# A change to a kernel

A Trainium2 kernel in Tile. Each change is traced through the code before it is run; then its result is given, and at the end why.

## The inputs

From the reference program:

~~~python
D_MODEL = 1024
BATCH = 1
SEQ = 512
DEPTH = 2
HEAD_DIM = 64
RET_HEADS = 4
DSA_HEADS = 4
DIL_HEADS = 8
RET_W = RET_HEADS * HEAD_DIM
DSA_W = DSA_HEADS * HEAD_DIM
DIL_W = DIL_HEADS * HEAD_DIM
D_MIX = RET_W + DSA_W + DIL_W
RET_CHUNK = 128
RET_ROPE_BASE = 10000.0
KV_LATENT = 128
IDX_HEADS = 8
IDX_DIM = 64
TOPK_MAX = 256
QUERY_BLOCK = 128
DIL_PATTERNS = ((128, 1), (512, 4), (2048, 16))
D_FF = 4 * D_MODEL
NORM_EPS = 1e-6
RET_COLS = 4 * RET_W
DSA_SIZES = (DSA_W, KV_LATENT, IDX_HEADS * IDX_DIM, IDX_DIM, IDX_HEADS)
DSA_COLS = sum(DSA_SIZES)
DIL_COLS = 3 * DIL_W
N_IN = RET_COLS + DSA_COLS + DIL_COLS
CHUNK = 64
Q_BLOCK = 128
FOX_HEADS = 8
FOX_HEAD_DIM = 64
FOX_WIDTH = FOX_HEADS * FOX_HEAD_DIM
POOL_WINDOWS = (2, 4, 8, 16)
POOL_GROUPS = len(POOL_WINDOWS)
POOL_WIDTH = D_MODEL - FOX_WIDTH
POOL_GROUP_DIM = POOL_WIDTH // POOL_GROUPS
EVEN_IN_WIDTH = 3 * FOX_WIDTH + FOX_HEADS + POOL_WIDTH
LRU_WIDTH = D_MODEL
LRU_HEADS = 4
CONV_WIDTH = 4
def setup_inputs(seed=0):
    out = dict(first_inputs(seed))
    for name, value in second_inputs(seed + 1).items():
        if name != "x":
            out[name + "_2"] = value
    return out
def setup_inputs(seed=0):
    import zlib
    import numpy as np
    out = dict(_drawn_inputs(seed))
    spreads = {}
    factors = {'ret_norm_w': 5.451,
     'dsa_kv_norm_w': 8.0,
     'od_conv_b_2': 3.669,
     'od_b_a_2': 56.383,
     'od_b_x_2': 23.049}
    for name, (base, spread) in spreads.items():
        noise = np.random.default_rng([zlib.crc32(name.encode()), seed]).standard_normal(out[name].shape)
        drawn = base * np.exp(spread * noise) if base else spread * noise
        out[name] = jnp.asarray(drawn.astype(out[name].dtype))
    for name, factor in factors.items():
        out[name] = (out[name] * factor).astype(out[name].dtype)
    return out
~~~

## The kernel

This version passes the check below. Parts that the changes do not touch are left out, as marked.

~~~python
import numpy as np
from contextlib import contextmanager
import concourse.bass as bass
import concourse.tile as tile
from concourse import mybir
from concourse._compat import with_exitstack
F = mybir.dt.float32
R = mybir.dt.float32r
B = mybir.dt.bfloat16
AF = mybir.ActivationFunctionType
OP = mybir.AluOpType
AX = mybir.AxisListType
S = 512
NB = 4
EPS = 1e-6
BIG = 1e30
TAKEN = -2e30
QOFF = [0, 128, 384, 768]
SOFF = [0, 512, 1024, 896]
TGROUPS = [[0], [1, 3], [2]]
_C = {}
_n = 0
# ... lines 23 to 25 left out
NCONST = _n
_V = {}
# ... lines 28 to 33 left out
NVEC = _n
def host_constants():
# ... lines 36 to 38 left out
    def put(name, v):
        o, w = _C[name]
        out[:, o:o + w] = v
    put("ident", np.eye(128))
    d = p + 384 - c
    mult = ((d >= 0) & (d <= 128)).astype(np.float64) + ((d >= 0) & (d % 4 == 0)) + ((d >= 0) & (d % 16 == 0))
    put("nlc", np.where(mult > 0, -np.log(np.maximum(mult, 1.0)), BIG))
    put("causal", np.where(d >= 0, 0.0, BIG))
    half = 32
    inv = np.float32(10000.0) ** (-np.arange(half, dtype=np.float32) / np.float32(half))
    ang = (np.arange(S, dtype=np.float32)[:, None] * inv.astype(np.float32)[None, :]).astype(np.float32)
    cos, sin = np.cos(ang).T, np.sin(ang).T
# ... lines 51 to 61 left out
    rc = np.zeros((128, 4, 16))
    for g, w in enumerate((2, 4, 8, 16)):
        rc[:, g, :] = 1.0 / np.minimum(np.arange(1, 17), w)
    put("rcount", rc.reshape(128, 64))
    return out, np.stack(tables).astype(np.float32), np.stack(decay).astype(np.float32)
def host_arrays(inp):
    g = {k: np.asarray(v) for k, v in inp.items()}
    out = {}
    def fm(w):
        k, n = w.shape
        return np.ascontiguousarray(
            w.reshape(k // 128, 128, n // 128, 128).transpose(2, 1, 0, 3).reshape(n // 128, 128, k))
    def tm(w):
        n = w.shape[1]
        return np.ascontiguousarray(w.reshape(2, 4, 128, n).transpose(0, 2, 1, 3).reshape(2, 128, 4 * n))
    def halves(w):
        return np.ascontiguousarray(
            w.reshape(2, 4, 128, 4, 2, 128).transpose(0, 3, 2, 4, 1, 5).reshape(2, 4, 128, 1024))
    out["x"] = np.ascontiguousarray(g["x"][0].T)
    out["const"], out["tables"], out["decay"] = host_constants()
    def feat(v):
        return v.reshape(-1, 128).T
    vec = np.zeros((128, NVEC), np.float32)
    def put(name, v):
        o, w = _V[name]
        vec[:, o:o + w] = v
    put("attn_norm", feat(g["attn_norm_w"]))
    put("mlp_norm", feat(g["mlp_norm_w"]))
    put("final_norm", feat(g["final_norm_w"]))
    put("ret_norm", feat(g["ret_norm_w"]))
    put("kv_norm", feat(g["dsa_kv_norm_w"]))
    for n in ("mix_pre", "mix_post", "ffn_pre", "ffn_post"):
        put(n, feat(g[n + "_g_2"]))
    put("pool_scale", feat(g["ev_pool_scale_2"]))
    put("conv_w", feat(g["od_conv_w_2"]))
    put("conv_b", feat(g["od_conv_b_2"]))
    put("b_a", feat(g["od_b_a_2"]))
    put("b_x", feat(g["od_b_x_2"]))
    put("lam", feat(g["od_lam_2"]))
    put("b_f", np.broadcast_to(np.tile(g["ev_b_f_2"].reshape(-1), 4)[None], (128, 32)))
    out["vec"] = vec
    w = g["w_in"]
    o = [0, 256, 512, 768, 1024, 1280, 1408, 1920, 1984, 1992, 2504, 3016, 3528]
    (rq, rk, rv, rg, dq, ckv, qi, ki, wi, lq, lk, lv) = [w[:, :, a:b] for a, b in zip(o[:-1], o[1:])]
    fmcols = np.concatenate([ki, ki, qi, ckv, dq, rq, rk, rg, lq, lk], axis=2)
    out["w1fm"] = np.stack([fm(fmcols[l]) for l in range(2)])
    rvw = np.concatenate([rv, wi], axis=2)
    out["w1ret"] = np.stack([tm(rvw[l]) for l in range(2)])
    out["w1dil"] = np.stack([np.stack([tm(lv[l][:, :256]), tm(lv[l][:, 256:])]) for l in range(2)])
    out["w1kv"] = np.concatenate([g["dsa_w_uk"], g["dsa_w_uv"]], axis=2)
    wo = g["w_out"]
    out["w1out"] = np.stack([fm(np.concatenate([wo[l, :256], wo[l, 512:]])) for l in range(2)])
    out["w1dsa"] = np.stack([fm(wo[l, 256:512]).reshape(2, 4, 128, 256).transpose(0, 2, 1, 3).reshape(2, 128, 1024)
                             for l in range(2)])
    out["w1up"] = np.stack([fm(g["w_up"][l]) for l in range(2)])
    out["w1down"] = np.stack([np.stack([fm(g["w_down"][l][1024 * i:1024 * i + 1024]) for i in range(4)])
                              for l in range(2)])
    e = g["ev_w_in_2"][0]
    q, k, v, f, u = e[:, :512], e[:, 512:1024], e[:, 1024:1536], e[:, 1536:1544], e[:, 1544:]
    out["evfm"] = fm(np.concatenate([q, k, u], axis=1))
    out["evv0"] = tm(np.concatenate([v[:, :256], f], axis=1))
    out["evv1"] = tm(v[:, 256:])
    out["evpool"] = np.ascontiguousarray(g["ev_pool_w_2"][0].transpose(1, 0, 2).reshape(128, 512))
    out["evout"] = halves(g["ev_w_out_2"][0])
    out["gate"] = np.stack([fm(g["ffn_w_gate_2"][l]) for l in range(2)])
    out["up"] = np.stack([fm(g["ffn_w_up_2"][l]) for l in range(2)])
    dn = g["ffn_w_down_2"]
    out["down012"] = np.stack([np.stack([fm(dn[l][768 * i:768 * i + 768]) for i in range(3)]) for l in range(2)])
    out["down3"] = np.stack([fm(dn[l][2304:]) for l in range(2)])
    out["odin"] = fm(g["od_w_in_2"][0])
    wa = g["od_w_a_2"][0].reshape(4, 2, 128, 2, 128).transpose(0, 2, 3, 1, 4).reshape(4, 128, 512)
    wx = g["od_w_x_2"][0].reshape(4, 2, 128, 2, 128).transpose(0, 2, 3, 1, 4).reshape(4, 128, 512)
    out["odgate"] = np.ascontiguousarray(np.concatenate([wa, wx], axis=2))
    out["odout"] = fm(g["od_w_out_2"][0])
    return out
class Net:
    def __init__(self, ctx, tc, I, out):
        self.tc, self.nc, self.I, self.out = tc, tc.nc, I, out
        nc = self.nc
        P = lambda name, bufs: ctx.enter_context(tc.tile_pool(name=name, bufs=bufs))
        PS = lambda name, bufs: ctx.enter_context(tc.tile_pool(name=name, bufs=bufs, space=bass.MemoryType.PSUM))
        self.cp = P("const", 1)
        self.wp = P("weights", 3)
        self.xp = P("normed", 8)
        self.tp = P("temps", 4)
        self.sp = P("small", 4)
        self.mm_ps = PS("mm", 4)
        self.st_ps = PS("st", 3)
        self.av_ps = PS("av", 1)
        self.uid = 0
        self.bg = None
        self.later = []
        self.const = self.cp.tile([128, NCONST], F, name="const_sb")
        self.vec = self.cp.tile([128, NVEC], F, name="vec_sb")
        self.x = [self.cp.tile([128, S], F, name=f"x{c}") for c in range(8)]
        nc.scalar.dma_start(self.vec, I["vec"])
        self.identb = self.cp.tile([128, 128], B, name="identb")
        nc.vector.memset(self.identb, 0.0)
        zero = self.cp.tile([128, 128], R, name="zero")
        nc.vector.memset(zero.bitcast(F), 0.0)
        self.keep_warm(14, of=zero)
        self.early = [self.wp.tile([128, 1056], F, tag="raw", name=self.name("raw")) for _ in range(3)]
        for c in range(8):
            nc.sync.dma_start(self.x[c], I["x"][c * 128:(c + 1) * 128, :])
            if c in (0, 3):
                cols = slice(c // 3 * 512, c // 3 * 512 + 512)
                for i, raw in enumerate(self.early):
                    nc.sync.dma_start(raw[:, cols], I["w1fm"][0, i, :, cols])
        nc.sync.dma_start(self.const, I["const"])
        self.ones2 = self.cp.tile([128, 2], F, name="ones2")
        nc.vector.memset(self.ones2, 1.0)
        self.mhalf = self.cp.tile([128, 8], F, name="mhalf")
        nc.vector.memset(self.mhalf, -0.5)
        self.ident = self.c("ident")
        nc.vector.tensor_copy(self.identb, self.ident)
    def c(self, name, a=0, b=None):
        o, w = _C[name]
        return self.const[:, o + a:o + (w if b is None else b)]
    def v(self, name, a, b=None):
        o, _ = _V[name]
        return self.vec[:, o + a:o + (a + 1 if b is None else b)]
    def name(self, s):
        self.uid += 1
        return f"{s}_{self.uid}"
    @contextmanager
    def phase(self, **bufs):
        with self.tc.tile_pool(name=self.name("phase"), bufs=1, reuse_waits="tile") as pool:
            self.pool, self.bufs = pool, bufs
            yield
    def get(self, tag, width, dt=F):
        return self.pool.tile([128, width], dt, tag=tag, name=self.name(tag), bufs=self.bufs[tag])
    def act(self):
        t = self.get("act", 2 * S, R)
        return t[:, :S], t[:, S:]
    def normed(self):
        t = self.xp.tile([128, 2 * S], R, tag="xg", name=self.name("xg"))
        return t[:, :S], t[:, S:]
    def temp(self, tag="t", bufs=None, width=S):
        kw = {} if bufs is None else {"bufs": bufs}
        return self.tp.tile([128, width], F, tag=tag, name=self.name(tag), **kw)
    def small(self, w=4, tag="s", bufs=None):
        kw = {} if bufs is None else {"bufs": bufs}
        if w > 4:
            return self.pool.tile([128, w], F, tag=f"{tag}{w}", name=self.name(tag), bufs=bufs or 2)
        return self.sp.tile([128, w], F, tag=f"{tag}{w}", name=self.name(tag), **kw)
    def mm_tile(self):
        return self.mm_ps.tile([128, S], F, tag="mm", name=self.name("mm"))
    def st_tile(self):
        return self.st_ps.tile([128, S], F, tag="st", name=self.name("st"))
    def av_tile(self):
        return self.av_ps.tile([128, S], F, tag="av", name=self.name("av"))
    def load(self, src, width):
        raw = self.wp.tile([128, 1056], F, tag="raw", name=self.name("raw"))
        self.nc.sync.dma_start(raw[:, :width], src)
        return raw
    def weights(self, src, width, low=None):
        nc = self.nc
        step = width // 2 if self.early else width
        raw = self.early.pop(0) if self.early else self.load(src, width)
        hi = self.wp.tile([128, 1056], R, tag="whi", name=self.name("whi"))
        lo = self.wp.tile([128, 1056], R, tag="wlo", name=self.name("wlo"))
        for a in range(0, width, step):
            sl = slice(a, a + step)
            nc.scalar.activation(hi[:, sl], raw[:, sl], AF.Copy)
            (low or nc.gpsimd).tensor_sub(lo[:, sl], raw[:, sl], hi[:, sl].bitcast(F))
        return hi, lo
    def split(self, t, low=None, to=None):
        nc = self.nc
        hi, lo = to or self.act()
        nc.scalar.activation(hi, t, AF.Copy)
        (low or nc.vector).tensor_sub(lo, t, hi.bitcast(F))
        return hi, lo
    def stacked(self, t, low=None):
        nc = self.nc
        ab = self.act()
        for h, s in enumerate(ab):
            own, other = slice(64 * h, 64 * h + 64), slice(64 - 64 * h, 128 - 64 * h)
            nc.scalar.activation(s[own], t[own], AF.Copy)
            (low or nc.vector).tensor_sub(s[other], t[own], s[own].bitcast(F))
        return ab
    def doubled(self, t, low=None):
        nc = self.nc
        ab, lo = self.act(), [self.get("lo", S, R) for _ in range(2)]
        for h, s in enumerate(ab):
            own, other = slice(64 * h, 64 * h + 64), slice(64 - 64 * h, 128 - 64 * h)
            nc.gpsimd.memset(lo[h][other].bitcast(F), 0.0)
            nc.scalar.activation(s[own], t[own], AF.Copy)
            nc.scalar.activation(s[other], t[own], AF.Copy)
            (low or nc.vector).tensor_sub(lo[h][own], t[own], s[own].bitcast(F))
        return ab, lo
    def head_product(self, ps, hh, stacked, rows, doubled, cols, last=True):
        mm = self.nc.tensor.matmul
        a, (b, lo) = stacked[hh], doubled
        mm(ps, a[:, rows], b[hh][:, cols], start=True, stop=False, skip_group_check=True)
        self.last_mm = mm(ps, a[:, rows], lo[hh][:, cols], start=False, stop=last, skip_group_check=True)
    def split_scaled(self, x, g, to=None):
        nc = self.nc
        hi, lo = to or self.act()
        nc.scalar.activation(hi, x, AF.Copy, scale=g)
        self.last_low = nc.vector.scalar_tensor_tensor(lo, x, g, hi.bitcast(F), op0=OP.mult, op1=OP.subtract)
        return hi, lo
    def mm3(self, ps, w, a, first, last):
        mm = self.nc.tensor.matmul
        mm(ps, w[0], a[0], start=first, stop=False, skip_group_check=True)
        mm(ps, w[0], a[1], start=False, stop=False, skip_group_check=True)
        self.last_mm = mm(ps, w[1], a[0], start=False, stop=last, skip_group_check=True)
    def fm_tile(self, w, acts, off=0):
        return self.fm_tiles([(w, off)], acts)[0]
    def fm_tiles(self, ws, acts):
        ps = [self.mm_tile() for _ in ws]
        n = len(acts)
        together = max(n - 2, 0)
        order = [(k, i) for k in range(together) for i in range(len(ws))]
        order += [(k, i) for i in range(len(ws)) for k in range(together, n)]
        for k, i in order:
            w, off = ws[i]
            sl = slice(off + k * 128, off + (k + 1) * 128)
            self.mm3(ps[i], (w[0][:, sl], w[1][:, sl]), acts[k], k == 0, k == n - 1)
            if i == len(ws) - 1 and k in (1, 4, 7):
                self.tick()
        self.catch_up()
        return ps
    def catch_up(self):
        for f in self.later:
            f()
        self.later = []
    def token_sums(self, x, g):
        nc, out = self.nc, []
        for k in range(4):
            b = [self.temp() for _ in range(2)]
            for i in range(2):
                nc.scalar.activation(b[i], x[k + 4 * i], AF.Copy, scale=g(k + 4 * i))
            (b11, b12), (b21, b22) = [(t[:, :256], t[:, 256:]) for t in b]
            f = self.get("sum", 2 * S)
            t1, t2, t3, t4 = [f[:, 256 * i:256 * i + 256] for i in range(4)]
            nc.gpsimd.tensor_sub(t1, b12, b11)
            nc.gpsimd.tensor_sub(t2, b22, t1)
            nc.gpsimd.tensor_sub(t3, b22, b12)
            nc.gpsimd.tensor_sub(t4, b21, t2)
            t = self.get("tok", 4 * S, R)
            hi, lo = t[:, :2 * S], t[:, 2 * S:]
            nc.scalar.activation(hi, f, AF.Copy)
            nc.vector.tensor_sub(lo, f, hi.bitcast(F))
            out.append((hi, lo))
        return out
    def pair_weights(self, src):
        nc = self.nc
        r0, r1 = (self.load(a, 1024) for a in src)
        (a11, a12), (a21, a22) = [(r[:, :S], r[:, S:2 * S]) for r in (r0, r1)]
        def parts(t, width, tags):
            pool = self.wp if tags[0] == "whi" else self.pool
            kw = {} if tags[0] == "whi" else {"bufs": self.bufs[tags[0]]}
            w = 1056 if tags[0] == "whi" else 1024
            hi, lo = (pool.tile([128, w], R, tag=tag, name=self.name(tag), **kw) for tag in tags)
            nc.scalar.activation(hi[:, :width], t, AF.Copy)
            nc.vector.tensor_sub(lo[:, :width], t, hi[:, :width].bitcast(F))
            return hi, lo
        a1 = parts(r0[:, :1024], 1024, ("whi", "wlo"))
        p, q = self.get("sum", 2 * S), self.get("sum", 2 * S)
        s1, s2, s3, s4 = p[:, :S], p[:, S:], q[:, :S], q[:, S:]
        nc.gpsimd.tensor_add(s1, a21, a22)
        nc.gpsimd.tensor_sub(s2, s1, a11)
        s12 = parts(p, 1024, ("shi", "slo"))
        nc.gpsimd.tensor_sub(s3, a11, a21)
        nc.gpsimd.tensor_sub(s4, a12, s2)
        s34 = parts(q, 1024, ("shi", "slo"))
        a2 = parts(a22, 512, ("whi", "wlo"))
        return a1, s12, s34, a2
    def seven(self, src, xg, tok, post):
        nc = self.nc
        a1, s12, s34, a2 = self.pair_weights(src)
        half = (slice(0, 256), slice(256, 512))
        def plain(j, i):
            return lambda k: tuple(part[:, half[i]] for part in xg[4 * j + k])
        def summed(i):
            return lambda k: tuple(part[:, 256 * i:256 * i + 256] for part in tok[k])
        def product(ps, w, j, b, first):
            for k in range(4):
                sl = slice(512 * j + 128 * k, 512 * j + 128 * k + 128)
                self.mm3(ps, (w[0][:, sl], w[1][:, sl]), b(k), first and k == 0, k == 3)
        p1, p2, p3 = (t[:, :256] for t in (self.mm_tile(), self.mm_tile(), self.st_tile()))
        r = self.get("r", 768)
        r1, r2, r3 = (r[:, 256 * i:256 * i + 256] for i in range(3))
        product(p1, a1, 0, plain(0, 0), True)
        product(p2, s12, 1, summed(1), True)
        product(p3, s12, 0, summed(0), True)
        nc.scalar.activation(r1, p1, AF.Copy)
        nc.vector.tensor_add(r2, p2, r1)
        yield
        t, u = self.temp(), self.temp()
        product(p1, a1, 1, plain(1, 0), False)
        product(p2, s34, 0, summed(2), False)
        nc.scalar.activation(t[:, half[0]], p1, AF.Copy)
        nc.vector.tensor_add(r3, p2, r1)
        nc.vector.tensor_add(u[:, half[1]], p3, r3)
        yield
        product(p2, a2, 0, summed(3), False)
        product(p3, s34, 1, plain(1, 1), False)
        nc.vector.tensor_add(u[:, half[0]], p2, r1)
        nc.vector.tensor_add(t[:, half[1]], p3, r2)
        post(t, u)
        yield
    def tm_half(self, ps, h, src, acts, width, low=None):
        if h == 0:
            ps = [self.mm_tile() for _ in range(NB)]
        w = self.weights(src, 4 * width, low)
        for tb in range(NB):
            ts = slice(tb * 128, (tb + 1) * 128)
            for k in range(4):
                sl = slice(k * width, (k + 1) * width)
                a = acts[4 * h + k]
                self.mm3(ps[tb][:, :width], (a[0][:, ts], a[1][:, ts]), (w[0][:, sl], w[1][:, sl]),
                         h == 0 and k == 0, h == 1 and k == 3)
        return ps
    def tm_tiles(self, srcs, acts, width, low=None):
        ps = self.tm_half(None, 0, srcs[0], acts, width, low)
        return enumerate(self.tm_half(ps, 1, srcs[1], acts, width))
    def tick(self):
        if self.bg is not None:
            next(self.bg, None)
    def after(self, inst, other):
        self.tc.add_manual_dep(inst.ins, other.ins.name, mybir.DependencyInfo(
            mybir.DependencyClass.NoSync, mybir.DependencyReason.DATA), reason="paced")
    def not_before(self, inst):
        self.after(inst, self.last_mm)
    def drain(self):
        if self.bg is not None:
            for _ in self.bg:
                pass
        self.bg = None
    def sumsq(self, chunks, g=None, acc=None, apart=False, eng=None):
        nc = self.nc
        acc = self.temp("acc", 1) if acc is None else acc
        accs = [acc]
        for i, t in enumerate(chunks):
            sq = acc if i == 0 else self.temp()
            if g is None:
                nc.scalar.activation(sq, t, AF.Square)
            else:
                nc.scalar.activation(sq, t, AF.Square, scale=g(i))
            if apart and i == len(chunks) - 1:
                accs.append(sq)
            elif i:
                (eng if eng and i <= 5 else nc.vector).tensor_add(acc, acc, sq)
        return accs
    def mean_sq(self, accs, dim, eps=EPS, warm=False):
        nc = self.nc
        ps = self.av_tile()
        for i, acc in enumerate(accs):
            for tb in range(NB):
                self.stat_mm = nc.tensor.matmul(
                    ps[:, 2 * tb:2 * tb + 2], acc[:, tb * 128:(tb + 1) * 128], self.ones2,
                    start=i == 0 and tb == 0, stop=i == len(accs) - 1, skip_group_check=True)
            if warm:
                self.keep_warm(7, self.stat_mm)
        var = self.small(4, "var")
        nc.vector.tensor_scalar(var, ps[:, 0:8:2], 1.0 / dim, eps, op0=OP.mult, op1=OP.add)
        return var
    def keep_warm(self, n, after=None, of=None):
        ps = self.st_tile()
        for _ in range(n):
            t = self.identb if of is None else of
            mm = self.nc.tensor.matmul(ps, t, t.unsqueeze(1).to_broadcast([128, 4, 128]),
                                       start=True, stop=True, skip_group_check=True)
            if after is not None:
                self.after(mm, after)
    def rsqrt(self, var):
        r = self.small(4, "rstd")
        self.nc.gpsimd.tensor_tensor(r, var, self.mhalf[:, 0:4], op=OP.pow)
        return r
    def spread_psum(self, r):
        nc = self.nc
        ps = self.av_tile()
        parts = [self.sp.tile([128, 4], B, tag=f"part{i}", name=self.name("part")) for i in range(3)]
        rest = self.small(4, "rest")
# ... lines 437 to 439 left out
        nc.vector.tensor_sub(parts[2], rest, parts[1])
        for i, b in enumerate(parts):
            for tb in range(NB):
                self.stat_mm = nc.tensor.matmul(
# ... lines 444 to 446 left out
    def spread(self, r):
        rb = self.temp("rb", 2)
        self.later.append(lambda: self.nc.scalar.activation(rb, self.spread_psum(r), AF.Copy))
        return rb
    def rstd(self, acc, dim):
        r = self.rsqrt(self.mean_sq(acc, dim))
        return r, self.spread(r)
    def values(self, n):
        return [self.get("v", NB * 512, R).rearrange("p (b h d) -> p b h d", b=NB, h=4) for _ in range(n)]
    def pair(self, v, i):
        return v[:, :, 2 * i:2 * i + 2]
    def put_values(self, v, tb, ps, r):
        nc = self.nc
        src = ps[:, 0:256].rearrange("p (h d) -> p h d", h=4)
        hi, lo = v[:, tb, :, 0:64], v[:, tb, :, 64:128]
        nc.scalar.activation(hi, src, AF.Copy, scale=r)
        nc.vector.scalar_tensor_tensor(lo, src, r, hi.bitcast(F), op0=OP.mult, op1=OP.subtract)
    def weighted_values(self, o, hh, pt, v):
        av = self.av_tile()
        mm = self.nc.tensor.matmul
        for sb in range(NB):
            sl = slice(SOFF[sb], SOFF[sb] + S - sb * 128)
            mm(av[:, sb * 128:], v[:, sb, hh], pt[0][:, sl], start=sb == 0, stop=sb == NB - 1,
               skip_group_check=True)
            self.last_mm = mm(av[0:64, sb * 128:], v[:, sb, hh, 0:64], pt[1][:, sl], start=False,
                              stop=sb == NB - 1, skip_group_check=True)
        o = o[64 * hh:64 * hh + 64]
        self.nc.scalar.activation(o, av[64:128], AF.Copy)
        self.nc.vector.tensor_add(o, o, av[0:64])
    def attend(self, pairs, fill):
        nc = self.nc
        got, heads = {}, {}
        def scores(h):
# ... lines 480 to 482 left out
            q, k, v, mask, extra, _ = got[p]
            pr = self.get("pr", 1280)
            mn, sm, rc = self.small(4, "mn"), self.small(4, "sm"), self.small(4, "rc")
            st = None if extra is None else extra(hh)
            for qb in range(NB):
# ... lines 488 to 495 left out
                nc.vector.tensor_tensor_reduce(sl, ps[:, :n], mask(qb), 1.0, 3e38, op0=OP.add, op1=OP.min,
                                               accum_out=mn[:, qb:qb + 1])
                nc.scalar.activation(sl, sl, AF.Exp, scale=-1.0, bias=mn[:, qb:qb + 1],
                                     accum_out=sm[:, qb:qb + 1])
            nc.vector.reciprocal(rc, sm)
            for qb in range(NB):
                sl = pr[:, QOFF[qb]:QOFF[qb] + (qb + 1) * 128]
                (nc.gpsimd if qb < 2 else nc.vector).tensor_scalar(sl, sl, rc[:, qb:qb + 1], None, op0=OP.mult)
            heads[h] = pr
        def transposed(h):
            pr = heads[h]
            ph, pl = self.get("ph", 1280, R), self.get("pl", 1280, R)
            for grp in TGROUPS:
                tr = self.st_tile()
# ... lines 510 to 515 left out
                sl = slice(SOFF[grp[0]], SOFF[grp[0]] + o)
                nc.scalar.activation(ph[:, sl], tr[:, :o], AF.Copy)
                nc.vector.tensor_sub(pl[:, sl], tr[:, :o], ph[:, sl].bitcast(F))
            heads[h] = (ph, pl)
        def weigh(h):
            p, hh = divmod(h, 2)
            if hh == 0:
                heads["o"] = self.get("o", S)
            self.weighted_values(heads["o"], hh, heads.pop(h), got[p][2])
            if hh == 1:
                got.pop(p)[5](heads.pop("o"))
# ... lines 527 to 538 left out
    def hybrid(self, l):
        with self.phase(act=10, lo=4, v=2, o=1, pr=2, ph=2, pl=2, score=1, gt=2):
            self.mixers(l)
        with self.phase(act=10, tok=4, sum=2, shi=3, slo=3, r=2):
            self.mlp(l)
    def mixers(self, l):
        nc, I = self.nc, self.I
        xg, rT, rb = self.pre_norm("attn_norm", l)
        def weights(i, low=None):
            return self.weights(I["w1fm"][l, i], 1024, low)
        def evac(ps, neg=False):
            t = self.temp()
            if neg:
                nc.vector.scalar_tensor_tensor(t, ps, -0.125, rb, op0=OP.mult, op1=OP.mult)
            else:
                nc.vector.tensor_mul(t, ps, rb)
            return t
        def proj(i, neg=False):
            return evac(self.fm_tile(weights(i), xg), neg)
# ... lines 558 to 563 left out
        for tb, ps in self.tm_tiles([I["w1ret"][l, h] for h in range(2)], xg, 264, nc.vector):
            nc.vector.tensor_scalar(wi[:, tb * 8:tb * 8 + 8], ps[:, 256:264], rT[:, tb:tb + 1],
                                    float(8.0 ** -0.5 * 64.0 ** -0.5), op0=OP.mult, op1=OP.mult)
            self.put_values(rv, tb, ps, rT[:, tb:tb + 1])
        score = self.get("score", 1152)
        soff = [None, 0, 256, 640]
        def index_scores(p):
            q = qi.pop(p)
            for hh in range(2):
                h = 2 * p + hh
                for qb in range(1, NB):
# ... lines 575 to 577 left out
                    self.head_product(ps[:, :n], hh, q, qs, ((ki[0], ki[0]), (ki[1], ki[1])), slice(0, n))
                    rl = self.temp()
                    nc.scalar.activation(rl[:, :n], ps[:, :n], AF.Relu)
                    sl = score[:, soff[qb]:soff[qb] + n]
# ... lines 582 to 595 left out
        def top_keys():
            for _ in range(16):
                for qb in range(1, NB):
                    sl = score[:, soff[qb]:soff[qb] + (qb + 1) * 128]
                    m8 = self.small(8, "m8")
                    first = nc.vector.max(m8, sl)
                    nc.vector.match_replace(sl, m8, sl, TAKEN)
                    self.not_before(first)
                    yield
            nc.vector.tensor_scalar(score, score, TAKEN, BIG, op0=OP.not_equal, op1=OP.mult)
            yield
        self.bg = top_keys()
        turn = self.get("pr", 1280)
        cosr, sinr = turn[:, :S], turn[:, S:2 * S]
        for i, t in enumerate((cosr, sinr)):
            self.not_before(nc.gpsimd.dma_start(t, I["tables"][i]))
            nc.gpsimd.tensor_mul(t, t, rb)
        def turned(i):
            ps = self.fm_tile(weights(i), xg)
            t = self.temp()
            for a in range(0, 128, 32):
                b = a ^ 32
                nc.scalar.activation(t[a:a + 32], ps[b:b + 32], AF.Copy)
            return ps, t
        def rotated(ps, t, scale=None):
            a = self.temp()
            nc.vector.scalar_tensor_tensor(a, ps, scale or 1.0, cosr, op0=OP.mult, op1=OP.mult)
            nc.vector.scalar_tensor_tensor(t, t, scale or 1.0, sinr, op0=OP.mult, op1=OP.mult)
            nc.vector.tensor_add(a, a, t)
            return self.stacked(a) if scale else self.doubled(a)
        mixed = {}
        def decayed(p, hh, rq, rk):
            ph, pl = self.get("ph", 1280, R), self.get("pl", 1280, R)
            dec = self.get("pr", 1280)
            nc.gpsimd.dma_start(dec, I["decay"][2 * p + hh])
            for grp in TGROUPS:
                ps = self.st_tile()
                w = 0
                for sb in grp:
# ... lines 635 to 637 left out
                    w += n
                t = self.temp()
                sl = slice(SOFF[grp[0]], SOFF[grp[0]] + w)
                nc.vector.tensor_mul(t[:, :w], ps[:, :w], dec[:, sl])
                self.split(t[:, :w], nc.gpsimd if w < 512 else nc.vector, to=(ph[:, sl], pl[:, sl]))
            return ph, pl
        def group_norm(o):
# ... lines 645 to 650 left out
            nc.vector.tensor_scalar(mu, mu, 1.0 / 64, None, op0=OP.mult)
            oc = self.temp()
            oc8 = oc.rearrange("p (g d) -> p g d", d=64)
            nc.vector.tensor_tensor(oc8, g8, mu.unsqueeze(2).to_broadcast([128, 8, 64]), op=OP.subtract)
            sq = self.temp()
            nc.scalar.activation(sq, oc, AF.Square)
            nc.vector.tensor_reduce(vr, sq.rearrange("p (g d) -> p g d", d=64), axis=AX.X, op=OP.add)
            nc.vector.tensor_scalar(vr, vr, 1.0 / 64, EPS, op0=OP.mult, op1=OP.add)
            nc.gpsimd.tensor_tensor(rs, vr, self.mhalf, op=OP.pow)
            nc.vector.tensor_tensor(oc8, oc8, rs.unsqueeze(2).to_broadcast([128, 8, 64]), op=OP.mult)
            return oc
        def gated(p, oc, gt):
            tr = self.st_tile()
            for tb in range(NB):
                nc.tensor.transpose(tr[:, tb * 128:(tb + 1) * 128], oc[:, tb * 128:(tb + 1) * 128], self.ident)
            nc.vector.scalar_tensor_tensor(gt, tr, self.v("ret_norm", 2 * l + p), gt, op0=OP.mult, op1=OP.mult)
            mixed["ret", p] = self.split(gt)
        def gate(p):
            gt = self.get("gt", S)
            nc.vector.tensor_mul(gt, self.fm_tile(weights(12 + p), xg), rb)
            nc.scalar.activation(gt, gt, AF.Silu)
            return gt
        lv, qk = [], []
        def put_dil_values(half, tiles):
            v = (va, vb)[half]
            for tb, ps in enumerate(tiles):
                self.put_values(v, tb, ps, rT[:, tb:tb + 1])
            lv.extend(self.pair(v, i) for i in range(2))
        def dil_qk(p):
            q = self.stacked(proj(14 + p, neg=True), nc.gpsimd)
            yield
            qk.append((q, self.doubled(proj(18 + p), nc.gpsimd)))
            yield
        tq, tk = turned(8), turned(10)
# ... lines 685 to 691 left out
        d1 = decayed(0, 1, rq, rk)
        o = self.get("o", S)
        self.weighted_values(o, 0, d0, self.pair(rv, 0))
        rk1 = rotated(*tk, 0.125)
# ... lines 696 to 701 left out
        d1 = decayed(1, 1, rq1, rk1)
        o = self.get("o", S)
        self.weighted_values(o, 0, d0, self.pair(rv, 1))
        next(first_qk)
# ... lines 706 to 712 left out
        def latent():
# ... lines 714 to 720 left out
            for p in range(2):
                ps = self.mm_tile()
                sl = slice(p * 128, (p + 1) * 128)
                self.mm3(ps, (wkh[:, sl], wkl[:, sl]), cg, True, True)
                t = self.temp()
                nc.vector.tensor_mul(t, ps, kb)
                dk.append(self.doubled(t))
# ... lines 728 to 753 left out
        def fill():
            next(more, None)
        def dsa_mask(qb):
            if qb == 0:
                return self.c("causal", 384)
            return score[:, soff[qb]:soff[qb] + (qb + 1) * 128]
        def into(*key):
            def put(o):
                mixed[key] = self.split(o)
            return put
        def dsa_pair(p):
            def got():
                self.drain()
                while len(dq) <= p or len(dv) <= p:
                    next(more)
                return dq[p], dk[p], dv[p], dsa_mask, None, into("dsa", p)
            return got
        def dil_pair(p):
            def got():
                while len(qk) <= p or len(lv) <= p:
                    next(more)
                return qk[p][0], qk[p][1], lv[p], lambda qb: self.c("nlc", 384 - 128 * qb), None, into("dil", p)
            return got
        self.attend([dil_pair(p) for p in range(4)] + [dsa_pair(p) for p in range(2)], fill)
        for _ in more:
# ... lines 779 to 785 left out
    def mlp(self, l):
        nc, I, x = self.nc, self.I, self.x
        xg, _, rb = self.pre_norm("mlp_norm", l)
        acts = {}
        def squared(j, ps):
            t = self.temp()
            nc.vector.scalar_tensor_tensor(t, ps, 0.0, rb, op0=OP.max, op1=OP.mult)
            nc.scalar.activation(t, t, AF.Square)
            acts[j] = self.split(t, nc.gpsimd)
        def up(js):
            for j, ps in zip(js, self.fm_tiles([(self.weights(I["w1up"][l, j], 1024, nc.vector), 0) for j in js], xg)):
                squared(j, ps)
        def both(j):
            def post(*tu):
                for i, t in enumerate(tu):
                    nc.vector.scalar_tensor_tensor(t, t, 0.0, rb, op0=OP.max, op1=OP.mult)
                    nc.scalar.activation(t, t, AF.Square)
                    acts[j + i] = self.split(t, nc.gpsimd)
            return self.seven([I["w1up"][l, j + i] for i in range(2)], xg, tok, post)
        def down(g, j):
            ps = self.fm_tile(self.weights(I["w1down"][l, g, j], 1024, nc.vector), [acts[8 * g + k] for k in range(8)])
            nc.vector.tensor_add(x[j], x[j], ps)
        left = []
        def pairs(js):
            for j in js:
                now = both(j)
                next(now)
                finish()
                next(now)
                left.append(now)
        def finish():
            while left:
                next(left.pop())
        up(range(3))
        tok = self.token_sums(x, lambda c: self.v("mlp_norm", 8 * l + c))
        up([3])
        pairs([4, 6])
        for g in range(4):
            if g < 3:
                pairs([8 * g + 8])
            down(g, 0)
            finish()
            for j in range(1, 8):
                down(g, j)
            if g < 2:
                pairs(range(8 * g + 10, 8 * g + 16, 2))
            elif g == 2:
                pairs([26, 28])
                up([30])
                finish()
                up([31])
    def out_half(self, src, acts, into=None):
        nc = self.nc
        for np_ in range(4):
            w = self.weights(src[np_], 1024)
            for j in range(2):
# ... lines 842 to 845 left out
                elif into[n] is None:
                    into[n] = self.get("m", S)
                    nc.scalar.activation(into[n], ps, AF.Copy)
                else:
                    nc.vector.tensor_add(into[n], into[n], ps)
                yield
    def final_norm(self):
# ... lines 853 to 855 left out
        fg = self.cp.tile([128, 8], F, name="fg")
        nc.vector.tensor_mul(fg, fw, g)
        xg = [self.split_scaled(self.x[c], fg[:, c:c + 1], self.normed()) for c in range(8)]
        v1 = self.mean_sq(self.sumsq(self.x), 1024)
        w2 = self.mean_sq(self.sumsq(self.x, lambda c: fw[:, c:c + 1], self.get("sg", S)), 1024, 0.0)
        r1 = self.rsqrt(v1)
        t = self.small(4, "w2")
        nc.vector.tensor_mul(t, r1, r1)
        nc.vector.tensor_mul(t, t, w2)
        nc.vector.tensor_scalar(t, t, EPS, None, op0=OP.add)
        r2 = self.rsqrt(t)
        rT = self.small(4, "rstd")
        nc.vector.tensor_mul(rT, r1, r2)
        rb = self.spread(rT)
        r1b = self.spread(r1)
        def normed():
            for c in range(8):
                nc.vector.scalar_tensor_tensor(self.x[c], self.x[c], fw[:, c:c + 1], r1b, op0=OP.mult, op1=OP.mult)
        return xg, rT, rb, normed
    def post_norm(self, m, name, l, then, last=False):
# ... lines 876 to 881 left out
        for c in range(8):
            mul = nc.vector.scalar_tensor_tensor(m[c], m[c], self.v(name, 8 * l + c), rb, op0=OP.mult, op1=OP.mult)
            eng = nc.gpsimd if last and c in (2, 4, 6) else nc.vector
            add = eng.tensor_add(self.x[c], self.x[c], m[c])
            order.append((mul, add, then(c)))
        if not last:
            prev = order[0][1]
            for (_, add, low), (mul, nxt, _) in zip(order, order[1:]):
                for inst in (mul, low, nxt):
                    self.after(inst, prev)
                    prev = inst
    def pre_norm(self, name, l):
        xg = [self.split_scaled(self.x[c], self.v(name, 8 * l + c), self.normed()) for c in range(8)]
        return (xg,) + self.rstd(self.sumsq(self.x), 1024)
    def post_pre_norm(self, m, post, pl, pre, l):
        xg = []
        def then(c):
            xg.append(self.split_scaled(self.x[c], self.v(pre, 8 * l + c), self.normed()))
            return self.last_low
        self.post_norm(m, post, pl, then)
        return (xg,) + self.rstd(self.sumsq(self.x, apart=True, eng=self.nc.gpsimd), 1024)
    def store(self, c):
        self.nc.sync.dma_start(self.out[c * 128:(c + 1) * 128, :], self.x[c])
    def even(self):
        with self.phase(act=6, lo=4, v=2, o=1, pr=2, ph=2, pl=2, m=8, sg=1, row=2):
            self.even_mixer()
    def even_mixer(self):
        nc, I = self.nc, self.I
        xg, rT, rb, norm_x = self.final_norm()
        def weights(i, low=None):
            return self.weights(I["evfm"][i], 1024, low)
        def evac(ps, neg=False):
            t = self.temp()
            if neg:
                nc.vector.scalar_tensor_tensor(t, ps, -0.125, rb, op0=OP.mult, op1=OP.mult)
            else:
                nc.vector.tensor_mul(t, ps, rb)
            return t
        def proj(i, neg=False):
            return evac(self.fm_tile(weights(i), xg), neg)
        one = self.ones2[:, 0:1].to_broadcast([128, S])
        def pooled(g, u):
            w = 2 << g
            cs = self.get("pr", 1280)[:, :S + 16]
            nc.vector.memset(cs[:, 0:16], 0.0)
            nc.vector.tensor_tensor_scan(cs[:, 16:], one, u, 0.0, op0=OP.mult, op1=OP.add)
            d = self.temp()
            nc.vector.tensor_sub(d, cs[:, 16:], cs[:, 16 - w:16 - w + S])
            h = self.small(16, "h", 2)
            nc.vector.tensor_mul(h, d[:, 0:16], self.c("rcount", g * 16, g * 16 + 16))
            nc.vector.tensor_sub(h, h, u[:, 0:16])
            nc.vector.scalar_tensor_tensor(d, d, 1.0 / w, u, op0=OP.mult, op1=OP.subtract)
            nc.vector.tensor_copy(d[:, 0:16], h)
            return self.split(d)
# ... lines 936 to 962 left out
        for tb in range(NB):
            nc.tensor.transpose(ps[0:8, tb * 128:(tb + 1) * 128], z[:, tb * 8:tb * 8 + 8], self.ident)
        lf = self.temp()
        nc.scalar.activation(lf[0:8], ps[0:8], AF.Copy)
        cum = self.temp()
        nc.vector.tensor_tensor_scan(cum[0:8], one[0:8], lf[0:8], 0.0, op0=OP.mult, op1=OP.add)
        mv, sg = self.get("row", S, R), self.get("sg", S)
        nc.gpsimd.memset(sg, 0.0)
        nc.vector.tensor_copy(mv, sg)
        nc.vector.tensor_copy(mv[0:8], one[0:8])
# ... lines 973 to 981 left out
        def make_qk(p):
            q = self.stacked(proj(p, neg=True))
            yield
            qk.append((q, self.doubled(proj(4 + p))))
        def others():
            outs = self.out_half(I["evout"][1], mixed[4:], m)
            yield from make_qk(0)
            for p in range(1, 4):
                yield from make_qk(p)
                yield
            yield from outs
        more = others()
        def pair(p):
            def extra(hh):
                st = self.get("row", S, R)
                h = 2 * p + hh
                nc.vector.tensor_scalar(st, sg, self.c("sel", h, h + 1), None, op0=OP.mult)
                return st, mv
            def put(o):
                mixed[p] = self.split(o)
            def got():
                while len(qk) <= p:
                    next(more)
                return qk[p][0], qk[p][1], lv[p], lambda qb: self.c("causal", 384 - 128 * qb), extra, put
            return got
        self.attend([pair(p) for p in range(4)], lambda: next(more, None))
        for _ in self.out_half(I["evout"][0], mixed[:4], m):
            pass
        self.normed_x = self.post_pre_norm(m, "mix_post", 0, "ffn_pre", 0)
    def log1pexp_neg_abs(self, z, w):
        nc = self.nc
        a, y, y2, s = (self.small(w, "lg", 4) for _ in range(4))
        nc.vector.scalar_tensor_tensor(a, z, -1.0, z, op0=OP.mult, op1=OP.max)
        nc.scalar.activation(a, a, AF.Tanh, scale=0.5)
        nc.vector.tensor_scalar(y, a, 3.0, None, op0=OP.add)
        nc.vector.reciprocal(y2, y)
# ... lines 1018 to 1026 left out
    def odd(self):
        with self.phase(act=8, gt=7, m=8, hs=8, gi=8, cs=2):
            self.odd_mixer()
    def odd_mixer(self):
        nc, I = self.nc, self.I
# ... lines 1032 to 1040 left out
        def conv(j, ps):
            xp = self.get("cs", S + 16)
            nc.vector.memset(xp[:, 13:16], 0.0)
            nc.vector.tensor_mul(xp[:, 16:], ps, rb)
            t = self.get("m", S)
            nc.scalar.activation(t, xp[:, 16:], AF.Identity, scale=self.v("conv_w", 24 + j),
                                 bias=self.v("conv_b", j))
            for k in range(3):
                nc.vector.scalar_tensor_tensor(t, xp[:, 13 + k:13 + k + S], self.v("conv_w", 8 * k + j), t,
                                               op0=OP.mult, op1=OP.add)
            y.append((t, self.split(t, nc.gpsimd)))
        def gates(hd):
            w = self.weights(I["odgate"][hd], 1024)
            acts = [y[2 * hd][1], y[2 * hd + 1][1]]
            for i in range(2):
                j = 2 * hd + i
                r, gi = self.get("hs", S), self.get("gi", S)
                ps = self.fm_tile(w, acts, off=256 * i)
                nc.scalar.activation(r, ps, AF.Sigmoid, bias=self.v("b_a", j))
                ps = self.fm_tile(w, acts, off=512 + 256 * i)
                nc.scalar.activation(gi, ps, AF.Sigmoid, bias=self.v("b_x", j))
                nc.gpsimd.tensor_mul(gi, gi, y[j][0])
                rs.append(r)
                gis.append(gi)
        def decay(j):
            a, r = y[j][0], rs[j]
            self.not_before(nc.scalar.activation(a, r, AF.Exp, scale=sp8[:, j:j + 1]))
            self.not_before(nc.scalar.activation(r, r, AF.Tanh, scale=sp4[:, j:j + 1]))
        def recur(j):
            a, r, gi = y[j][0], rs[j], gis[j]
            self.not_before(nc.scalar.activation(r, r, AF.Sqrt))
            nc.vector.scalar_tensor_tensor(r, a, 1.0, r, op0=OP.add, op1=OP.mult)
            nc.vector.tensor_mul(gi, gi, r)
            nc.vector.tensor_tensor_scan(r, a, gi, 0.0, op0=OP.mult, op1=OP.add)
        def gated(j):
            t = gt[j]
            self.not_before(nc.scalar.activation(t, t, AF.Gelu_apprx_tanh))
            nc.vector.tensor_mul(t, t, rs[j])
            acts.append(self.split(t))
        def win(j, low=nc.vector):
            return self.weights(I["odin"][j], 1024, low)
        def tile_in(j):
            return self.fm_tile(win(j), xg)
        gt, ahead = [], []
        def gate_tile():
            ps = self.fm_tile(ahead.pop(0) if ahead else win(len(gt)), xg)
            t = self.get("gt", S)
            nc.vector.tensor_mul(t, ps, rb)
            gt.append(t)
        first = [(self.weights(I["odin"][8 + j], 1024, nc.vector), 0) for j in range(3)]
        for j, ps in enumerate(self.fm_tiles(first, xg)):
            conv(j, ps)
        for j in range(3, 8):
# ... lines 1094 to 1101 left out
        for f, js in ((decay, range(4)), (decay, range(4, 8)), (recur, range(4)), (recur, range(4, 8)),
                      (gated, range(2)), (gated, range(2, 5)), (gated, range(5, 8))):
            gate_tile()
            while len(ahead) < 2 and len(gt) + len(ahead) < 8:
                ahead.append(win(len(gt) + len(ahead), nc.gpsimd))
            for j in js:
                f(j)
        m = []
        for j in range(8):
            ps = self.fm_tile(self.weights(I["odout"][j], 1024), acts)
            t = self.get("m", S)
            nc.scalar.activation(t, ps, AF.Copy)
            m.append(t)
        self.normed_x = self.post_pre_norm(m, "mix_post", 1, "ffn_pre", 1)
    def ffn(self, l):
        with self.phase(act=8, m=8, tok=4, sum=2, shi=2, slo=2, r=2):
            self.swiglu(l)
    def swiglu(self, l):
        nc, I = self.nc, self.I
        xg, rT, rb = self.normed_x
        acts, m, left = {}, [], []
        def product(j, t, u):
            nc.scalar.activation(t, t, AF.Silu)
            nc.vector.tensor_mul(t, t, u)
            acts[j] = self.split(t, nc.gpsimd)
        def tile(ps):
            t = self.temp()
            nc.vector.tensor_mul(t, ps, rb)
            return t
        def plain(n, j):
            return self.weights(I[n][l, j], 1024, nc.vector), 0
        def both(j):
            def post(t, u):
                nc.vector.tensor_mul(t, t, rb)
                nc.vector.tensor_mul(u, u, rb)
                product(j, t, u)
            return self.seven([I[n][l, j] for n in ("gate", "up")], xg, tok, post)
        def pairs(js):
            for j in js:
                now = both(j)
                next(now)
                finish()
                next(now)
                left.append(now)
        def finish():
            while left:
                next(left.pop())
        def down(g, n, j):
            src = I["down012"][l, g, j] if g < 3 else I["down3"][l, j]
            ps = self.fm_tile(self.weights(src, n * 128, nc.vector), [acts[6 * g + k] for k in range(n)])
            if g == 0:
                t = self.get("m", S)
                nc.scalar.activation(t, ps, AF.Copy)
                m.append(t)
            else:
                nc.vector.tensor_add(m[j], m[j], ps)
# ... lines 1158 to 1161 left out
        pairs(range(2, 6))
        for g, n in enumerate((6, 6, 6, 4)):
            if g < 3:
                pairs([6 * g + 6])
# ... lines 1166 to 1181 left out
def tile_net(ctx, tc, I, out):
    net = Net(ctx, tc, I, out)
    net.hybrid(0)
    net.hybrid(1)
    net.even()
    net.ffn(0)
    net.odd()
    net.ffn(1)
def kernel(**inputs):
    import concourse.bacc as _bacc
    from concourse.bass_utils import run_bass_kernel_spmd as _run
    nc = _bacc.Bacc("TRN2", target_bir_lowering=False, num_devices=1, dynamic_dma_scratch_size=4096)
    arrays = host_arrays(inputs)
    I = {n: nc.dram_tensor(f"in_{n}", a.shape, F, kind="ExternalInput").ap() for n, a in arrays.items()}
    out = nc.dram_tensor("out_x", (1024, S), F, kind="ExternalOutput").ap()
    with tile.TileContext(nc) as tc:
        tile_net(tc, I, out)
    r = _run(nc, [{f"in_{n}": a for n, a in arrays.items()}], core_ids=[0])
    return np.ascontiguousarray(r.results[0]["out_x"].T)[None]
~~~

## The check

Each version is built for the chip and then run in the instruction-level simulator with its race detector on. The run must end, and the outputs must be finite and agree with the reference within bounds. A version can fail by a data race, a semaphore race, a deadlock, NaN or inf, wrong values, a read of memory that it has not written, or a refusal by the build. The simulator fills memory that was never written with NaN and refuses most reads of bytes that still belong to an earlier tile. Tile gives a tile its slot at its first write; tiles of one tag take their slots in the order in which the code first writes them, while other ready work may be reordered; a deadlock over slots is found when the kernel is built. The race detector takes semaphore waits and drains, with what follows from them, as order. Queue order serves between TensorE's matmuls and transposes, except in the row-tile case below; on another engine it does not order a compute instruction's write after an earlier compute instruction's read, whatever the distance. It also counts as data races, when nothing orders them, two engines on one PSUM bank and 32-partition quadrant, reads included; two matmuls from different row tiles of one tiling mode into one bank and quadrant; and two Pool instructions in which different Q7 cores both read or both write the same 16 partitions, the cores being counted from each operand's start partition. A wait on an engine's compute instruction covers its earlier compute instructions. Most reads of SBUF or PSUM bytes last written under another tensor's name are refused, padding included.

## Change 1, to the kernel above

~~~diff
--- before.py
+++ after.py
@@ -160,7 +160,7 @@
         zero = self.cp.tile([128, 128], R, name="zero")
         nc.vector.memset(zero.bitcast(F), 0.0)
         self.keep_warm(14, of=zero)
-        self.early = [self.wp.tile([128, 1056], F, tag="raw", name=self.name("raw")) for _ in range(3)]
+        self.early = [self.wp.tile([128, 1056], F, tag="raw", name=self.name("raw"), bufs=4) for _ in range(3)]
         for c in range(8):
             nc.sync.dma_start(self.x[c], I["x"][c * 128:(c + 1) * 128, :])
             if c in (0, 3):
@@ -211,7 +211,7 @@
     def av_tile(self):
         return self.av_ps.tile([128, S], F, tag="av", name=self.name("av"))
     def load(self, src, width):
-        raw = self.wp.tile([128, 1056], F, tag="raw", name=self.name("raw"))
+        raw = self.wp.tile([128, 1056], F, tag="raw", name=self.name("raw"), bufs=4)
         self.nc.sync.dma_start(raw[:, :width], src)
         return raw
     def weights(self, src, width, low=None):
@@ -222,7 +222,7 @@
         lo = self.wp.tile([128, 1056], R, tag="wlo", name=self.name("wlo"))
         for a in range(0, width, step):
             sl = slice(a, a + step)
-            nc.scalar.activation(hi[:, sl], raw[:, sl], AF.Copy)
+            self.last_high = nc.scalar.activation(hi[:, sl], raw[:, sl], AF.Copy)
             (low or nc.gpsimd).tensor_sub(lo[:, sl], raw[:, sl], hi[:, sl].bitcast(F))
         return hi, lo
     def split(self, t, low=None, to=None):
@@ -286,12 +286,12 @@
             f()
         self.later = []
     def token_sums(self, x, g):
-        nc, out = self.nc, []
+        nc, out, high = self.nc, [], self.last_high
         for k in range(4):
-            b = [self.temp() for _ in range(2)]
-            for i in range(2):
-                nc.scalar.activation(b[i], x[k + 4 * i], AF.Copy, scale=g(k + 4 * i))
-            (b11, b12), (b21, b22) = [(t[:, :256], t[:, 256:]) for t in b]
+            b1, b2 = self.temp("b1", 1), self.temp()
+            for i, b in enumerate((b1, b2)):
+                nc.scalar.activation(b, x[k + 4 * i], AF.Copy, scale=g(k + 4 * i))
+            (b11, b12), (b21, b22) = [(b[:, :256], b[:, 256:]) for b in (b1, b2)]
             f = self.get("sum", 2 * S)
             t1, t2, t3, t4 = [f[:, 256 * i:256 * i + 256] for i in range(4)]
             nc.gpsimd.tensor_sub(t1, b12, b11)
@@ -300,7 +300,7 @@
             nc.gpsimd.tensor_sub(t4, b21, t2)
             t = self.get("tok", 4 * S, R)
             hi, lo = t[:, :2 * S], t[:, 2 * S:]
-            nc.scalar.activation(hi, f, AF.Copy)
+            self.after(nc.scalar.activation(hi, f, AF.Copy), high)
             nc.vector.tensor_sub(lo, f, hi.bitcast(F))
             out.append((hi, lo))
         return out
@@ -340,25 +340,23 @@
                 sl = slice(512 * j + 128 * k, 512 * j + 128 * k + 128)
                 self.mm3(ps, (w[0][:, sl], w[1][:, sl]), b(k), first and k == 0, k == 3)
         p1, p2, p3 = (t[:, :256] for t in (self.mm_tile(), self.mm_tile(), self.st_tile()))
-        r = self.get("r", 768)
-        r1, r2, r3 = (r[:, 256 * i:256 * i + 256] for i in range(3))
+        r, t, u = self.get("r", 256), self.temp(), self.temp()
         product(p1, a1, 0, plain(0, 0), True)
         product(p2, s12, 1, summed(1), True)
         product(p3, s12, 0, summed(0), True)
-        nc.scalar.activation(r1, p1, AF.Copy)
-        nc.vector.tensor_add(r2, p2, r1)
+        nc.scalar.activation(r, p1, AF.Copy)
+        nc.vector.tensor_add(t[:, half[1]], p2, r)
         yield
-        t, u = self.temp(), self.temp()
         product(p1, a1, 1, plain(1, 0), False)
         product(p2, s34, 0, summed(2), False)
         nc.scalar.activation(t[:, half[0]], p1, AF.Copy)
-        nc.vector.tensor_add(r3, p2, r1)
-        nc.vector.tensor_add(u[:, half[1]], p3, r3)
+        nc.vector.tensor_add(u[:, half[1]], p2, r)
+        nc.vector.tensor_add(u[:, half[1]], p3, u[:, half[1]])
         yield
         product(p2, a2, 0, summed(3), False)
         product(p3, s34, 1, plain(1, 1), False)
-        nc.vector.tensor_add(u[:, half[0]], p2, r1)
-        nc.vector.tensor_add(t[:, half[1]], p3, r2)
+        nc.vector.tensor_add(u[:, half[0]], p2, r)
+        nc.vector.tensor_add(t[:, half[1]], p3, t[:, half[1]])
         post(t, u)
         yield
     def tm_half(self, ps, h, src, acts, width, low=None):
~~~

### Trace

1. The hunks in order.
 - `self.early` tiles: tag `raw` of `self.wp` gets `bufs=4`, where the pool default is 3.
 - `load`: the same `bufs=4` on the same tag and shape [128, 1056] F.
 - `weights`: the ACT copy into `hi` is recorded as `self.last_high`.
 - `token_sums`: `high` is captured on entry. The first scaled chunk moves from temp tag `t` to a new tag `b1` with one slot. The ACT copy into tok `hi` gets a `self.after(..., high)` edge.
 - `seven`: `r` shrinks from 768 to 256 columns, and `t`, `u` are named at the top. r2 now lives in `t[:, half[1]]` and r3 in `u[:, half[1]]`. PSUM tiles p1, p2, p3 keep their tags.

2. Tag `raw`. Both creation sites in view give `bufs=4` and one shape, so the tag has one consistent count. The kernel already has per-tag overrides of this kind in another pool, such as `self.temp("acc", 1)`. The early tiles take the first three slots: at c=0 each gets columns 0:512 and at c=3 columns 512:1024. `weights` pops them in order, with `step = width // 2` = 512 while the list is non-empty, so the two trips read 0:512 and 512:1024. Both are written. The fourth weight call goes to `load`, whose DMA writes `raw[:, :width]` before any read. From the fifth load on, each takes a slot whose ACT and low-part readers have been waited for. Columns 1024:1056 are read only where the width is 1056, and `4 * 264` = 1056 is then loaded too. No stale column is read.

3. Does the extra DMA in flight bring an ordering hazard? The Trainium skill page on DMA says that two DMAs are not ordered by sharing a queue, only by a completion wait. Each load targets its own slot. A reused slot is gated by the release of its readers, and its first ACT reader depends on the load's own write. Nothing rests on DMA order.

4. Space. `raw` adds 1056*4 = 4224 B per partition and `b1` adds 512*4 = 2048 B, so 6272 B everywhere. In the `mlp` and `ffn` phases, `r=2` gives back 2*(3072-1024) = 4096 B, for a net +2176 B there.
 Fixed part afterwards:
 - const pool: the visible fields ident 128, nlc 512, causal 512, rcount 64 and sel (taken as 8) give 4896 B; vec 210 columns gives 864 B; x 16384, identb 256, zero 512, ones2, mhalf and fg 96. Sum 23008.
 - weights: 10*4224 = 42240. Normed: 8*4096 = 32768.
 - temps: t 8192, acc 2048, rb 4096, b1 2048. Sum 16384.
 - small: about ten tags of four 32 B slots, 1280.
 Total 115680.
 Phases:
 - `mlp`: 40960 + 32768 + 8192 + 12288 + 12288 + 2048 = 108544, total 224224.
 - `ffn`: 32768 + 16384 + 32768 + 8192 + 8192 + 8192 + 2048 = 108544, the same total.
 - mixers: 40960 + 8192 + 16384 + 2048 + 30720 + 4608 + 4096 = 107008, total 222688 plus a few hundred bytes of small tiles.
 - even: 104448. odd: 100480. Both are lower.
 The skill's SBUF page gives 224 KiB = 229376 B active. The kernel sets the scratch to 4096, which leaves 225280. The old `mlp` total of 222048 already exceeds 208 KiB, so the default 16 KiB carveout cannot apply. Slack is about 1056 B. The field widths on lines 23 to 33 are left out, so this sum has some uncertainty; on what is printed it fits.

5. Tag `b1` with one slot. At k=0 ACT writes `b1` with x[0] and `b2` with x[4]. Pool reads them in `tensor_sub(t1, b12, b11)`, then t2, t3, t4. The last reader of `b1` is t3 (`b22, b12`). At k=1 ACT waits for that read before writing `b1`. t1 to t4 need nothing from the next trip, so at k=3 the chain ends in the same way. Could holding `b2` in tag `t` close a cycle? One slot per trip is used against two before, and t4 releases it. There is no cycle.

6. The added edge. `after(inst, other)` makes the tok `hi` copy follow `high`. In `mlp`, `up(range(3))` runs first, so `high` is the ACT copy of the third `w1up` weight, earlier in the code and on the same engine. Could the edge meet a slot cycle? Tag `sum` has two slots, so at k=2 the Pool write into `f` waits for the tok copies of k=0, and these now wait for `high`. `high` needs a `raw` slot and a `whi` slot, released by earlier weights' copies and matmuls. Those read `xg` and earlier acts, none of which comes from `token_sums`. All the edges point backward in code. In `swiglu` the call lies in left-out lines, but `self.last_high` exists by then and can only name an earlier ACT instruction. It is a NoSync edge that carries no data. The copy of `f` itself still waits on Pool through the tile dependency.

7. `seven`, values. Old: r1 = p1, r2 = p2 + r1, r3 = p2' + r1, and the results were t0 = p1', u1 = p3 + r3, u0 = p2'' + r1, t1 = p3' + r2. New: `r` = p1, t1 = p2 + r, u1 = p2' + r, u1 = p3 + u1, u0 = p2'' + r, t1 = p3' + t1. Could something overwrite t1 between stages 1 and 3? The only write to `t` in stage 2 is `nc.scalar.activation(t[:, half[0]], p1, AF.Copy)`, columns 0:256, while t1 is columns 256:512. For u, `half[0]` is written only in stage 3. `post` reads both tiles after all four halves are written. The values are the same.

8. Are the operands legal? `tensor_add(t[:, half[1]], p3, t[:, half[1]])` has one PSUM input and one SBUF input, with output exactly over the SBUF input. The skill's vector page ties the two-port hazard for overlapping operands to single-source SBUF modes; a `tensor_tensor` never enters them. Same-engine read-after-write is not made safe by the DRAIN, so the order u1 write, then u1 read, needs a semaphore. It is a dependency on one tile's bytes, which the tile framework tracks and waits for. The fp32 partition ranges all start at 0.

9. PSUM order. `nc.scalar.activation(r, p1, AF.Copy)` reads p1 before stage 2 accumulates into it, and `tensor_add(u[:, half[1]], p2, r)` reads p2 before stage 3 does. These reads sit in the same places relative to the products as before. The start flag is still set only by `first and k == 0`, so the bank's written-bits carry through. ACT reading p1 and DVE reading p2 are in separate banks.

10. Slots of tag `t` (4), since `t` is now first written in stage 1. Run `pairs([4, 6])`. j=4, stage 1: t4 takes one. `finish()` is empty. Stage 2: u4 takes one. j=6, stage 1: t6 takes the third while t4 and u4 are live. `finish()` then runs stage 3 of j=4. Does it need another temp? It writes only `t`, `u` and acts from `self.split`, so no. t4 and u4 are then released, and u6 takes a slot in stage 2. The peak is 3, or 4 if u6 comes before release.
 Middle trip: `pairs([8])` leaves t8 and u8 live over `down(0, 0)`, which uses no temp, then `finish()`.
 Last trip: `pairs([26, 28])`, `up([30])` takes one temp beside t28 and u28, which makes three. In `swiglu`, a plain tile pair beside an unfinished pair would make four. The new window, stage 1 to stage 2, contains only `finish()`. First writes run t4, u4, t6, u6, matching code order, so no tile waits on a later one.

11. Tag `r` (2 slots): r4 is live until u4's half 0 in stage 3. r6 takes the second in its stage 1. r8's first write comes after stage 3 of j=4 in code, and that frees r4. No cycle arises. `r` is fully written at 256 columns before each read.

12. Weighing. No certain fault was found. The riskiest new access is t6's early first write in stage 1. It is closed by `finish()` using no further temp and by the peak of three live slots. The remaining doubt is the space total of step 4, about 1 KiB under the limit and resting partly on unseen widths. The forecast is that the version builds and gives the same values.

Verdict before the run: it passes the check (chance of passing: 84 in 100).

### Result

The version passed the check.

## Why change 1 passed

A near version was refused by the build:

~~~text
ValueError: I-3311: Engine Pool is invalid for TensorScalarPtr instruction. Must be DVE. A scalar_tensor_tensor runs only on the Vector engine (DVE), and the compiler refuses the program. Use nc.vector.scalar_tensor_tensor
  line 1183, in tile_net: net.hybrid(0)
  line 542, in hybrid: self.mlp(l)
  line 819, in mlp: tok = self.token_sums(x, lambda c: self.v("mlp_norm", 8 * l + c))
  line 299, in token_sums: stt(t2, x22, g2, t1, op0=OP.mult, op1=OP.subtract)
~~~

From that version to this one:

~~~diff
--- before.py
+++ after.py
@@ -288,16 +288,15 @@
     def token_sums(self, x, g):
         nc, out, high = self.nc, [], self.last_high
-        stt = nc.gpsimd.scalar_tensor_tensor
         for k in range(4):
-            b1, g2 = self.temp("b1", 2), g(k + 4)
-            nc.scalar.activation(b1, x[k], AF.Copy, scale=g(k))
-            b11, b12 = b1[:, :256], b1[:, 256:]
-            x21, x22 = x[k + 4][:, :256], x[k + 4][:, 256:]
+            b1, b2 = self.temp("b1", 1), self.temp()
+            for i, b in enumerate((b1, b2)):
+                nc.scalar.activation(b, x[k + 4 * i], AF.Copy, scale=g(k + 4 * i))
+            (b11, b12), (b21, b22) = [(b[:, :256], b[:, 256:]) for b in (b1, b2)]
             f = self.get("sum", 2 * S)
             t1, t2, t3, t4 = [f[:, 256 * i:256 * i + 256] for i in range(4)]
             nc.gpsimd.tensor_sub(t1, b12, b11)
-            stt(t2, x22, g2, t1, op0=OP.mult, op1=OP.subtract)
-            stt(t4, x21, g2, t2, op0=OP.mult, op1=OP.subtract)
-            stt(t3, x22, g2, b12, op0=OP.mult, op1=OP.subtract)
+            nc.gpsimd.tensor_sub(t2, b22, t1)
+            nc.gpsimd.tensor_sub(t3, b22, b12)
+            nc.gpsimd.tensor_sub(t4, b21, t2)
             t = self.get("tok", 4 * S, R)
             hi, lo = t[:, :2 * S], t[:, 2 * S:]
~~~

The narrowest place is `token_sums`. It drops one temp slot per trip by moving the first scaled chunk to `self.temp("b1", 1)`, but keeps the scaling on ScalarE: `nc.scalar.activation(b, x[k + 4 * i], AF.Copy, scale=g(k + 4 * i))`. Pool then sees only plain SBUF subtractions such as `nc.gpsimd.tensor_sub(t2, b22, t1)`. The near version let Pool scale and subtract in one instruction, `stt(t2, x22, g2, t1, op0=OP.mult, op1=OP.subtract)`. The build stopped at that line with "Engine Pool is invalid for TensorScalarPtr instruction. Must be DVE". The deciding rule, that `scalar_tensor_tensor` runs only on the Vector engine, comes from the message.

The single `b1` slot is safe because its last reader, `nc.gpsimd.tensor_sub(t3, b22, b12)`, needs nothing from the next trip. The edge on the tok copy points to an ACT copy issued earlier.

In `seven`, `t[:, half[1]]` and `u[:, half[1]]` carry the old r2 and r3. The writes before `post` that could spoil them go only to `half[0]`, so the values stay the same. The build also shows that the larger `raw` and `b1` fit.

On a chip. No chip run of this version is shown, and a pass in the simulator leaves that open.

The trace in hindsight. Steps 5, 7 and 10 decided it: the `b1` slot is released within its trip, the partial sums sit in halves nobody overwrites, and the earlier first write of `t` meets only `finish()`, which takes no temp. The byte sums of step 4 recount to 115680, 108544 and 224224, leaving about 1,000 B. The const widths there rested on left-out lines; the build settles that the pools fit, not the exact slack. Steps 6 and 10 touched left-out `swiglu` lines; the pass settles that no slot deadlock arises there. Operand legality was tested in step 8 only for `seven`, so the Pool operations of `token_sums` went unchecked, though their instruction kind is unchanged.

To carry over. When scaling in a Pool chain is moved or fused to save a buffer, check that Pool may run the resulting instruction: `tensor_sub` on SBUF tiles built here, `scalar_tensor_tensor` did not. When a scratch tile is folded into an output tile, check that writes before the last read stay in the other half.
